# A change to a kernel

A Trainium2 kernel in Tile. Each change is traced through the code before it is run; then its result is given, and at the end why.

## The inputs

From the reference program:

~~~python
D_MODEL = 1024
BATCH = 1
SEQ = 1024
DEPTH = 2
CTX_LEN = 256
GRID_W = 64
CHUNK = 64
EPS = 1e-6
MLSTM_HEAD_DIM = 128
MLSTM_WIDTH = D_MODEL // 2
MLSTM_HEADS = MLSTM_WIDTH // MLSTM_HEAD_DIM
S5_WIDTH = D_MODEL - MLSTM_WIDTH
S5_GROUP = 16
S5_GROUPS = S5_WIDTH // S5_GROUP
S5_STATE = 64
GDN_HEAD_DIM = 128
GDN_WIDTH = D_MODEL
GDN_HEADS = GDN_WIDTH // GDN_HEAD_DIM
FFN_HIDDEN = ((8 * D_MODEL + 3 * 256 - 1) // (3 * 256)) * 256
EVEN_IN = 4 * MLSTM_WIDTH + 4 * MLSTM_HEADS + S5_WIDTH
ODD_IN = 4 * GDN_WIDTH + 4 * GDN_HEADS
kernel_name = "hybrid_mlstm_s5_gdn_prefix_dit"
~~~

The reference program's inputs, by name, type and shape:

~~~text
x: float32 [1, 1024, 1024]
c: float32 [1, 1024]
ctx: float32 [1, 256, 1024]
c_ctx: float32 [1024]
ada_w: float32 [2, 1024, 6144]
ada_b: float32 [2, 6144]
norm1_w: float32 [2, 1024]
norm2_w: float32 [2, 1024]
ffn_w1: float32 [2, 1024, 2816]
ffn_w3: float32 [2, 1024, 2816]
ffn_w2: float32 [2, 2816, 1024]
final_norm_w: float32 [1024]
ev_w_in: float32 [1, 1024, 2576]
ev_i_bias: float32 [1, 2, 4]
ev_f_bias: float32 [1, 2, 4]
ev_head_norm_w: float32 [1, 512]
ev_lam_re: float32 [1, 2, 32, 64]
ev_lam_im: float32 [1, 2, 32, 64]
ev_log_dt: float32 [1, 2, 32]
ev_b_re: float32 [1, 2, 32, 64, 16]
ev_b_im: float32 [1, 2, 32, 64, 16]
ev_c_re: float32 [1, 2, 32, 16, 64]
ev_c_im: float32 [1, 2, 32, 16, 64]
ev_d: float32 [1, 512]
ev_w_glu: float32 [1, 512, 1024]
ev_w_out: float32 [1, 1024, 1024]
od_w_in: float32 [1, 1024, 4128]
od_conv_w: float32 [1, 3, 3, 1, 3072]
od_a_log: float32 [1, 2, 8]
od_dt_bias: float32 [1, 2, 8]
od_head_norm_w: float32 [1, 1024]
od_w_out: float32 [1, 1024, 1024]
~~~

## The kernel

This version passes the check below. Parts that the changes do not touch are left out, as marked.

~~~python
from contextlib import ExitStack
import concourse.bass as bass
import concourse.tile as tile
from concourse import mybir
F32 = mybir.dt.float32
F32R = mybir.dt.float32r
BF16 = mybir.dt.bfloat16
I32 = mybir.dt.int32
AF = mybir.ActivationFunctionType
ALU = mybir.AluOpType
AX = mybir.AxisListType
PSUM = bass.MemoryType.PSUM
DRAM = bass.MemoryType.DRAM
P = 128
D = 1024
KB = D // P
NCTX = 256
NLAT = 1024
T = NCTX + NLAT
NCH = T // P
CHUNKS = [(0, 256), (256, 512), (768, 512)]
EPS = 1e-6
BIG = -1.0e30
# ... lines 24 to 30 stand in the diff
F3, F4 = 18, 12
G1, G2, G3 = 2, 2, 14
N1, N2, N3, M2 = 40, 45, 68, 12
W1, W2, NI, NJ, NP, NK, NQ, NR = 1, 2, 2, 2, 4, 2, 10, 8
self_end = object()
class Kernel:
    def __init__(self, tc, ins, out, dumps=None, stop=None):
        self.tc = tc
        self.nc = tc.nc
        self.ins = ins
        self.out = out
        self.dumps = dumps or {}
        self.stop = stop
    def dump(self, name, ap):
        if name in self.dumps:
            self.nc.sync.dma_start(out=self.dumps[name], in_=ap)
    def pool(self, name, bufs=1, space=None, st=None, other=False):
        if other:
            self.tc.swap_default_side()
            try:
                return self.pool(name, bufs, space, st)
            finally:
                self.tc.swap_default_side()
        kw = {} if space is None else {"space": space}
        if space is not DRAM:
            kw["reuse_waits"] = "tile"
        return (st or self.ctx).enter_context(self.tc.tile_pool(name=name, bufs=bufs, **kw))
    def open_banks(self, d, m, c=0):
        self.banks.close()
        self.psd = self.pool("psd", d, PSUM, st=self.banks)
        self.psm = self.pool("psm", m, PSUM, st=self.banks)
        self.psc = self.pool("psc", c, PSUM, st=self.banks) if c else None
    def tri(self, out, fill_keep, fill_else, base, chan, step, op):
        nc = self.nc
        nc.gpsimd.memset(out, fill_keep)
        nc.gpsimd.affine_select(out=out, in_=out, pattern=[[step, out.shape[-1]]], compare_op=op,
                                fill=fill_else, base=base, channel_multiplier=chan)
    def constants(self):
        nc, c = self.nc, self.const
        self.ident = c.tile([P, P], F32, name="ident")
        self.tri(self.ident, 0.0, 1.0, 0, 1, -1, ALU.not_equal)
        self.ones = c.tile([P, P], F32, name="ones")
        nc.vector.memset(self.ones, 1.0)
    def rsqrt(self, out, v, pool, shape, iters=3):
        nc = self.nc
        t = pool.tile(shape, I32, name="rs_i")
        nc.vector.tensor_scalar(out=t, in0=v.bitcast(I32), scalar1=1, scalar2=None,
                                op0=ALU.logical_shift_right)
        nc.vector.tensor_scalar(out=out.bitcast(I32), in0=t, scalar1=-1.0, scalar2=float(0x5F3759DF),
                                op0=ALU.mult, op1=ALU.add)
        a = pool.tile(shape, F32, name="rs_a")
        for _ in range(iters):
            nc.vector.tensor_tensor(out=a, in0=out, in1=out, op=ALU.mult)
            nc.vector.scalar_tensor_tensor(out=a, in0=a, scalar=-0.5, in1=v, op0=ALU.mult, op1=ALU.mult)
            nc.vector.scalar_tensor_tensor(out=out, in0=a, scalar=1.5, in1=out, op0=ALU.add, op1=ALU.mult)
    def load_w(self, w, r0, kb, cols, n=P, pool=None, place=None):
        nc = self.nc
        cols = cols if isinstance(cols, tuple) else (cols,)
        m = n * len(cols)
        raw = self.wraw.tile([P, KB * P], F32, name="w_raw")[:, :kb * m].rearrange("p (k n) -> p k n", n=m)
        for j, c in enumerate(cols):
            nc.sync.dma_start(out=raw[:, :, j * n:(j + 1) * n], in_=w[r0:r0 + kb * P, c:c + n].rearrange("(k p) n -> p k n", p=P))
        pool = pool or self.wsp
        place = place or [pool.tile([P, KB * P], F32R, name=f"w_{p}") for p in ("hi", "lo")]
        hi, lo = (t[:, :kb * m].rearrange("p (k n) -> p k n", n=m) for t in place)
        nc.scalar.copy(out=hi, in_=raw)
        self.w_lo_engine.tensor_tensor(out=lo, in0=raw, in1=hi.bitcast(F32), op=ALU.subtract)
        return hi, lo
    def mm3(self, ps, lhs, rhs, first, last):
        (lh, ll), (rh, rl) = lhs, rhs
        mm = self.nc.tensor.matmul
        mm(ps, lh, rh, start=first, stop=False)
        mm(ps, lh, rl, start=False, stop=False)
        mm(ps, ll, rh, start=False, stop=last)
# ... lines 105 to 111 stand in the diff
    def cond_vectors(self, cp):
        nc, ins = self.nc, self.ins
        rows = cp.tile([16, P], F32, name="c_rows")
        nc.sync.dma_start(out=rows[0:8], in_=ins["c"].rearrange("b (k p) -> (b k) p", p=P))
        nc.sync.dma_start(out=rows[8:16], in_=ins["c_ctx"].rearrange("(k p) -> k p", p=P))
        th = cp.tile([16, P], F32, name="c_th")
        nc.scalar.activation(out=th, in_=rows, func=AF.Tanh, scale=0.5)
        nc.vector.scalar_tensor_tensor(out=th, in0=th, scalar=1.0, in1=rows, op0=ALU.add, op1=ALU.mult)
        ps = self.psm.tile([P, 512], F32, name="c_ps", tag="pm")
        nc.tensor.transpose(ps[:, :16], th, self.ident[:16, :16])
        self.svec = self.const.tile([P, KB, 32], F32, name="svec")
        nc.vector.memset(self.svec, 0.0)
        nc.vector.tensor_scalar(out=self.svec[:, :, 0:2], in0=ps[:, :16].rearrange("p (v k) -> p k v", v=2),
                                scalar1=0.5, scalar2=None, op0=ALU.mult)
        self.mod = self.const.tile([P, 2, 48, 2], F32, name="mod")
        self.amod = self.const.tile([P, 2, 2, KB, 2], F32, name="amod")
    def cond_columns(self, cp):
        nc, ins = self.nc, self.ins
        self.adab = self.const.tile([P, 2, 48], F32, name="adab")
        for i in range(2):
            br = cp.tile([48, P], F32, name=f"b_rows{i}")
            nc.sync.dma_start(out=br, in_=ins["ada_b"][i].rearrange("(k p) -> k p", p=P))
            pb = self.psm.tile([P, 512], F32, name="b_ps", tag="pm")
            nc.tensor.transpose(pb[:, :48], br, self.ident[:48, :48])
            nc.vector.tensor_copy(self.adab[:, i], pb[:, :48])
        nr = cp.tile([64, P], F32, name="n_rows")
        nc.sync.dma_start(out=nr[0:16], in_=ins["norm1_w"].rearrange("i (k p) -> (i k) p", p=P))
        nc.sync.dma_start(out=nr[16:32], in_=ins["norm2_w"].rearrange("i (k p) -> (i k) p", p=P))
        nc.sync.dma_start(out=nr[32:36], in_=ins["ev_head_norm_w"].rearrange("i (k p) -> (i k) p", p=P))
        nc.sync.dma_start(out=nr[36:40], in_=ins["ev_d"].rearrange("i (k p) -> (i k) p", p=P))
        nc.sync.dma_start(out=nr[40:48], in_=ins["od_head_norm_w"].rearrange("i (k p) -> (i k) p", p=P))
        pn = self.psm.tile([P, 512], F32, name="n_ps", tag="pm")
        nc.tensor.transpose(pn[:, :48], nr[:48], self.ident[:48, :48])
        self.ncols = self.const.tile([P, 48], F32, name="ncols")
        nc.vector.tensor_copy(self.ncols, pn[:, :48])
        self.hnw = self.const.tile([P, 4], F32, name="hnw")
        nc.vector.tensor_scalar(out=self.hnw, in0=self.ncols[:, 32:36], scalar1=0.5, scalar2=None, op0=ALU.mult)
    def cond_steps(self, i, m):
        nc = self.nc
        w = self.ins["ada_w"][i]
        ps = self.psm.tile([P, 512], F32, name="a_ps", tag="pm")
        for k in range(KB):
            raw = self.araw.tile([P, D], F32, name="a_raw", tag="a_raw")
            self.last_load = nc.sync.dma_start(out=raw, in_=w[k * P:(k + 1) * P, m * D:(m + 1) * D]).ins
# ... lines 156 to 178 left out
    def norm_rstd(self, ssum_cols, n, scale=1.0 / D):
# ... lines 180 to 190 left out
    def norm_feed(self, key, b, x, first=0, last=KB - 1):
# ... lines 192 to 201 left out
        if b == last:
# ... lines 203 to 211 left out
    def acts(self, ci):
        n = CHUNKS[ci][1]
        pool = self.hy2 if ci == 2 else self.hy
        return tuple(pool.tile([P, KB, n], F32R, name=f"h{p}{ci}") for p in "hl")
    def norm_part(self, i, s, ci, o, n, hs, rstd=None):
# ... lines 217 to 229 left out
        last = None
        for b in range(KB):
# ... lines 232 to 235 left out
            if last is not None:
                low(b - 1, last)
            last = tmp
            yield
        low(KB - 1, last)
    side = iter(())
    def pull(self, n=1):
        for _ in range(n):
            if next(self.side, self_end) is self_end:
                return
    def set_side(self, pieces):
        for _ in self.side:
            pass
# ... lines 249 to 265 left out
    def load_x(self, hs):
# ... lines 267 to 269 left out
        junk = hs[2][1].rearrange("p k t -> p (k t)")[:, :D]
        for ci, (t0, n) in enumerate(CHUNKS):
# ... lines 272 to 275 left out
            for j in range(n // P):
                raw = self.araw.tile([P, D], F32, name="x_raw", tag="a_raw")
# ... lines 278 to 293 left out
    def even_consts(self):
        nc, c = self.nc, self.const
        self.cum = []
        for r in range(2):
            m = c.tile([P, P], F32, name=f"cum{r}")
            nc.gpsimd.memset(m, 1.0)
            nc.gpsimd.affine_select(out=m, in_=m, pattern=[[1 - 2 * r, P]], compare_op=ALU.is_ge,
                                    fill=0.0, base=0, channel_multiplier=2 * r - 1)
# ... lines 302 to 305 left out
        for r in range(2):
            f = self.small.tile([P, P], F32, name="mk_f")
            nc.gpsimd.memset(f, 0.0)
            nc.gpsimd.affine_select(out=f, in_=f, pattern=[[1 - 2 * r, P]], compare_op=ALU.is_ge,
                                    fill=BIG, base=0, channel_multiplier=2 * r - 1)
# ... lines 311 to 313 left out
    def even_select(self, c):
        nc = self.nc
        self.sel = c.tile([P, 8, P], BF16, name="g_sel")
        for r in range(2):
            for h in range(4):
                f = self.small.tile([P, P], F32, name="mk_f")
                nc.gpsimd.memset(f, 0.0)
                for b in range(2):
                    nc.gpsimd.affine_select(out=f, in_=f, pattern=[[0, P]], compare_op=ALU.not_equal, fill=1.0,
                                            base=-(64 * b + 32 * r + h), channel_multiplier=1)
                nc.gpsimd.tensor_copy(self.sel[:, r * 4 + h], f)
    def onehot(self, out, row):
        nc = self.nc
        nc.gpsimd.memset(out, 0.0)
        nc.gpsimd.affine_select(out=out, in_=out, pattern=[[0, out.shape[-1]]], compare_op=ALU.not_equal,
                                fill=1.0, base=-row, channel_multiplier=1)
# ... lines 330 to 358 left out
        for ci, (t0, n) in enumerate(CHUNKS):
# ... lines 360 to 362 left out
    def mlstm_gates(self, gk):
# ... lines 364 to 396 left out
        bp = gp.tile([P, NCH, 2, 32], F32, name="g_bp")
        lp = gp.tile([P, NCH, 2, 32], F32, name="g_lp")
        nc.vector.memset(bp, 0.0)
        nc.vector.memset(lp, 0.0)
        for r in range(2):
            nc.vector.tensor_copy(bp[:, :, r, 0:4], bcol[:, r])
# ... lines 403 to 410 left out
        for c0 in range(0, NCH, 4):
            k = min(4, NCH - c0)
            pt = self.psm.tile([P, 512], F32, name="g_pt", tag="pm")
            for c in range(k):
                nc.tensor.transpose(pt[:64, c * P:(c + 1) * P], bp[:, c0 + c].rearrange("p r x -> p (r x)"), self.ident)
# ... lines 416 to 477 left out
    def mlstm_load(self, h, t, dp, wp):
# ... lines 479 to 483 left out
        with self.tc.issue_after(self.last_load):
            load("kT", 1, dp)
            load("qT", 0, dp)
            load("so", 3, dp)
    def mlstm_states(self, h, t, dp, wp):
        nc = self.nc
        kT, vT = t["kT"], t["vT"]
# ... lines 491 to 493 left out
        for c0, k in ((0, 4), (6, 4), (4, 2)):
            pt = self.psd.tile([P, 512], F32, name="k_pt", tag="pd")
            for c in range(k):
                nc.tensor.transpose(pt[:, c * P:(c + 1) * P], kT[:, (c0 + c) * P:(c0 + c + 1) * P], self.ident)
# ... lines 498 to 518 left out
    def mlstm_weights(self, g, t, u, sp):
# ... lines 520 to 522 left out
        for c in range(k):
            sl = slice((c0 + c) * P, (c0 + c + 1) * P)
            nc.tensor.matmul(pst[:, c * P:(c + 1) * P], t["kT"][:, sl], t["qT"][:, sl], start=True, stop=True)
# ... lines 526 to 592 left out
    def mlstm_outputs(self, dp, wp, sp):
        ts = [{} for _ in range(4)]
        us = [{} for _ in self.GROUPS]
# ... lines 596 to 623 left out
    def take(gen, n):
        for _ in range(n):
            if next(gen, self_end) is self_end:
                return
            yield
    def emit(self, *streams):
        for _ in self.merge(streams):
            pass
# ... lines 632 to 638 left out
    def take(gen, n):
        for _ in range(n):
            if next(gen, self_end) is self_end:
                return
            yield
    def run_pieces(self, *streams):
        with self.tc.manual_schedule(engines={mybir.EngineType.PE}):
            for _ in self.merge(streams):
                pass
    @staticmethod
    def merge(streams):
        turns = sorted(((j + 0.5) / n, i) for i, (_, n) in enumerate(streams) for j in range(n))
        for _, i in turns:
            if next(streams[i][0], self_end) is not self_end:
                yield
        for g, _ in streams:
# ... lines 655 to 837 left out
    def s5_out_matrices(self):
# ... lines 839 to 841 left out
        with ExitStack() as s1:
# ... lines 843 to 851 left out
            for q in range(4):
                kt = p.tile([P, 240], F32, name="s5_kt", bufs=2)
                for r in range(2):
# ... lines 855 to 879 left out
                    else:
                        V.tensor_copy(kt[:, 0:112], pk[:, 0:112])
                        mid = kt[:, 112:128]
                        V.tensor_tensor(out=mid, in0=mid, in1=pk[:, 112:128], op=ALU.add)
                        V.scalar_tensor_tensor(out=mid, in0=eye, scalar=self.ncols[:, 36 + q:37 + q], in1=mid, op0=ALU.mult, op1=ALU.add)
# ... lines 885 to 893 left out
        for ub, ci in [(ub, ci) for ci in range(3) for ub in range(3)] + [(3, ci) for ci in range(3)]:
# ... lines 895 to 906 left out
    def s5_states(self, sp, tp):
# ... lines 908 to 937 left out
        for i in range(1, C):
            f0, b0, f1, b1 = fslot(i - 1), bslot(i - 1), fslot(i), bslot(i)
            t1 = tp.tile([P, 2, 16, 2], F32, name="s5_t1")
            t2 = tp.tile([P, 2, 16, 2], F32, name="s5_t2")
# ... lines 942 to 986 left out
    def entry(self, hs, mp, keep, st):
# ... lines 988 to 994 left out
        def emit(gen, n=1000):
            for _ in self.take(gen, n):
                pass
        x = self.load_x(hs)
        with ExitStack() as s1:
# ... lines 1000 to 1002 left out
            next(poles)
# ... lines 1004 to 1076 left out
    def split_y(self, k, ci, y, scale=None, engine=None):
# ... lines 1078 to 1086 left out
        for ci in self.ys:
# ... lines 1088 to 1096 left out
    def out_proj(self, i, w_out, chunks, first, after, begun, places):
        nc = self.nc
        ys = self.ys
        for ci in chunks:
# ... lines 1101 to 1110 left out
        def block(d, w, ci, mid=0):
            update(d, ci, self.dense(w, lambda k: (ys[ci][0][:, k], ys[ci][1][:, k]), KB, CHUNKS[ci][1], mid=mid))
        half = KB // 2
        with self.in_pe_order():
            for d, (w, ps) in enumerate(begun):
                for ci in chunks:
                    for _ in self.out_products(w, {ci: ps[ci]}, (KB - 1,)):
                        pass
# ... lines 1119 to 1126 left out
        for ci in chunks:
            for d in range(half, KB):
                block(d, ws[d - half], ci, 1 if d == half else 2)
                self.pull(1 if d == half else 2)
# ... lines 1131 to 1133 left out
    def ffn(self, i, chunks, hs, w0, st, cond, unit, after, ready):
# ... lines 1135 to 1141 left out
        def up(m, w, mid=0):
            gh = gp.tile([P, nt], F32R, name="g_hi")
            gl = gp.tile([P, nt], F32R, name="g_lo")
            for ci in chunks:
                t0, n = CHUNKS[ci][0] - T + nt, CHUNKS[ci][1]
                rhs = lambda k: (hs[ci][0][:, k], hs[ci][1][:, k])
                p1 = self.dense(w[0], rhs, KB, n, mid=mid)
                self.pull(mid)
                p3 = self.dense(w[1], rhs, KB, n, mid=4 * mid)
                self.pull(5 * mid)
# ... lines 1152 to 1166 left out
        def down(ms, last):
            nw = 4 if len(ms) < 3 else 2
            load = lambda d0, place=None: self.load_w(w2, ms[0] * P, len(ms), d0 * P, n=nw * P, place=place)
            if not last:
# ... lines 1171 to 1180 left out
            for ci in chunks:
                n = min(unit, CHUNKS[ci][1])
                for o in range(0, CHUNKS[ci][1], n):
                    for d in range(KB):
# ... lines 1185 to 1188 left out
                        self.pull((0, 1, 0, 1, 2, 2, 2, 2)[d])
# ... lines 1190 to 1192 left out
        up(0, w0, 1)
        self.set_side(iter(()))
        self.order.close()
        def more(m):
            up(m, self.ffn_load(i, m))
            for _ in range(8 if m == 1 else 4):
                next(cond, None)
# ... lines 1200 to 1205 left out
    def layer0(self):
# ... lines 1207 to 1273 left out
        places = ([wr.tile([P, KB * P], F32R, name=f"w_{p}") for p in ("hi", "lo")] for _ in range(KB // 2))
        self.hs = self.out_ffn(0, w_out, (0, 1, 2), begun, places, wst.close, [(0, 5)] + [(1, m) for m in range(6)], self.layer1_norm,
                               lambda: self.early_w.append(self.load_w(self.ins["od_w_in"][0], 0, KB, 0 if self.early_w else D)))
    def out_ffn(self, i, w_out, chunks, begun, places, between, cond, after, ready=lambda: None):
# ... lines 1278 to 1282 left out
        hs, hn = {}, {}
# ... lines 1284 to 1286 left out
        w0 = []
        self.order = ExitStack()
        self.out_proj(i, w_out, chunks, lambda: w0.extend(self.ffn_load(i, 0)), norm2, begun, places)
        between()
        with ExitStack() as s0:
            if cond:
                self.araw = self.pool("araw", 2, st=s0, other=True)
            self.ffn(i, chunks, hs, w0, s0, self.cond_many(cond), 512 if i == 0 else 256, lambda ci, o, n: after(ci, o, n, hn), ready)
# ... lines 1295 to 1303 left out
    def odd_consts(self, c, kp):
# ... lines 1305 to 1307 left out
        self.sel3 = kp.tile([P, 20, P], BF16, name="sel3")
        s1 = ExitStack()
        with s1:
# ... lines 1311 to 1313 left out
            for b in (0, 64, 96):
                nc.gpsimd.affine_select(out=f, in_=f, pattern=[[-1, 20], [0, P]], compare_op=ALU.not_equal,
                                        fill=1.0, base=-b, channel_multiplier=1)
            nc.vector.tensor_copy(self.sel3, f)
            m = self.om = {}
            def tri(name, parts):
                f = t.tile([P, P], F32, name="m_f")
                nc.gpsimd.memset(f, 1.0)
                for p0, p1, up in parts:
                    s = 1 if up else -1
                    nc.gpsimd.affine_select(out=f[p0:p1], in_=f[p0:p1], pattern=[[s, P]], compare_op=ALU.is_ge,
                                            fill=0.0, base=-s * p0, channel_multiplier=-s)
# ... lines 1326 to 1372 left out
    def gdn_gate_rows(self, hs, w, ci, mid=0):
        t0, n = CHUNKS[ci]
        ps = self.dense(w, lambda k: (hs[ci][0][:, k], hs[ci][1][:, k]), KB, n, mid=mid)
# ... lines 1376 to 1414 left out
        self.gdec = gk.tile(S, F32, name="dg_dec")
        nc.scalar.activation(out=self.gdec, in_=self.gtot, func=AF.Exp)
        gED = gk.tile([P, 8, 2, 2, NCH], F32, name="dg_ED")
        self.gE, self.gD = gED[:, :, 0], gED[:, :, 1]
        self.gED = gED
        self.gpre = gk.tile([P, 8, 3, 2, NCH], F32, name="dg_pre")
        col, row, end = (self.gpre[:, :, a].rearrange("p h r c -> p r c h") for a in (0, 1, 2))
        for r in range(2):
            nc.vector.tensor_tensor(out=col[:, r], in0=self.lnb[:, r], in1=self.gcum[:, r], op=ALU.subtract)
            nc.scalar.copy(out=row[:, r], in_=self.gcum[:, r])
            nc.vector.tensor_tensor(out=end[:, r], in0=col[:, r], in1=self.gtot[:, r], op=ALU.add)
        self.gF = gk.tile([P, 8, 8], F32, name="dg_F")
        self.hw1 = gk.tile([P, 8], F32, name="dg_hw")
        tmp.close()
    def conv_taps(self):
        nc = self.nc
        self.wcv = self.const.tile([P, 24, 9], F32, name="wcv")
        for q in range(3):
            rows = self.wraw.tile([P, KB * P], F32, name="w_raw")
            nc.sync.dma_start(out=rows[:9], in_=self.ins["od_conv_w"][0].rearrange("a b o n -> (a b o) n")[:, q * D:(q + 1) * D])
            pt = self.psm.tile([P, 512], F32, name="cv_pt", tag="pm")
            for b in range(KB):
                nc.tensor.transpose(pt[:, b * 9:b * 9 + 9], rows[:9, b * P:(b + 1) * P], self.ident[:9, :9])
            nc.vector.tensor_copy(self.wcv[:, q * KB:(q + 1) * KB].rearrange("p b t -> p (b t)"), pt[:, :72])
    def conv_images(self, st):
        nc = self.nc
        cp = self.pool("cv", 1, st=st)
        self.img = []
        for i in range(2):
            g = cp.tile([P, 18, 66], F32, name=f"img{i}")
            l = cp.tile([P, NCTX + 2], F32, name=f"row{i}")
            nc.gpsimd.memset(g, 0.0)
            nc.gpsimd.memset(l, 0.0)
            self.img.append((g, l))
        self.nimg = 0
    def conv_input(self, hs, w, img, chunks, mid=0):
        nc = self.nc
        g, l = img
        for ci in chunks:
            t0, n = CHUNKS[ci]
            ps = self.dense(w, lambda k: (hs[ci][0][:, k], hs[ci][1][:, k]), KB, n, mid=mid)
            if ci == 0:
                nc.scalar.copy(out=l[:, 1:1 + NCTX], in_=ps)
# ... lines 1458 to 1465 stand in the diff
        if blk not in self.early:
            w = self.load_w(self.ins["od_w_in"][0], 0, KB, w0)
            self.conv_input(hs, w, img, (0, 1, 2) if with_ctx else (1, 2), mid=mid)
        wc = lambda i: self.wcv[:, blk, i:i + 1]
        off = NCTX if with_ctx else 0
        units = [(out[:, 0:NCTX], (NCTX,), {i: l[:, i - 3:i - 3 + NCTX] for i in (4, 3, 5)})] if with_ctx else []
        for hf in range(2):
            taps = {}
            for i in (4, 0, 1, 2, 3, 5, 6, 7, 8):
                dy, dx = divmod(i, 3)
                taps[i] = g[:, 8 * hf + dy:8 * hf + dy + 8, dx:dx + 64]
            units.append((out[:, off + 512 * hf:off + 512 * hf + 512], (8, 64), taps))
        for o, shape, taps in units:
            n = o.shape[-1]
            acc = self.psc.tile([P, 512], F32, name="cv_acc", tag="pc")[:, :n]
            a = acc.rearrange("p (r c) -> p r c", c=64) if len(shape) == 2 else acc
            for i, src in taps.items():
                if i == 4:
                    nc.scalar.activation(out=a, in_=src, func=AF.Copy, scale=wc(4))
                else:
                    nc.vector.scalar_tensor_tensor(out=a, in0=src, scalar=wc(i), in1=a, op0=ALU.mult, op1=ALU.add)
            th = pool.tile([P, 512], F32, name="cv_th")
            nc.scalar.activation(out=th[:, :n], in_=acc, func=AF.Tanh, scale=0.5)
            nc.vector.scalar_tensor_tensor(out=o, in0=th[:, :n], scalar=1.0, in1=acc, op0=ALU.add, op1=ALU.mult)
            next(self.base, None)
    def to_tokens(self, src, nch, dst, ssq, pool):
        nc = self.nc
        for c0 in range(0, nch, 4):
            k = min(4, nch - c0)
            with self.tc.high_priority(offset=HP):
                pt = self.psm.tile([P, 512], F32, name="tt_ps", tag="pm")
                for c in range(k):
                    nc.tensor.transpose(pt[:, c * P:(c + 1) * P], src[:, (c0 + c) * P:(c0 + c + 1) * P], self.ident)
                if dst is not None:
                    t = pool.tile([P, 512], F32, name="tt_t")
                    nc.scalar.copy(out=t[:, :k * P], in_=pt[:, :k * P])
                    nc.sync.dma_start(out=dst[:, c0:c0 + k].rearrange("p c d -> p (c d)"), in_=t[:, :k * P])
                if ssq is not None:
                    sq = pool.tile([P, P], F32, name="tt_sq", bufs=1)
                    for c in range(k):
                        nc.scalar.activation(out=sq, in_=pt[:, c * P:(c + 1) * P], func=AF.Square, accum_out=ssq[:, c0 + c:c0 + c + 1])
            yield
    def gdn_gate(self, hs, hw, ci, qp, n=1):
        nc = self.nc
# ... lines 1510 to 1516 stand in the diff
            nc.sync.dma_start(out=self.z_dr[h, :, t0 - NCTX:t0 - NCTX + nt], in_=zz)
    def gdn_gate_w(self, h):
        return self.load_w(self.ins["od_w_in"][0], 0, KB, 3 * D + h * P)
    LATE = 6
    def gdn_project(self, hs, h, tp, qp, kp):
        last = h == 7
        kqv = [None] * 3
        def start():
# ... lines 1525 to 1531 stand in the diff
        if last:
            start()
        self.conv_block(hs, h * P, h, qT, False, qp)
        kqv[1] = qT
# ... lines 1536 to 1542 stand in the diff
        self.conv_block(hs, 2 * D + h * P, 16 + h, vT, True, qp)
        kqv[2] = vT
    def gdn_keys(self, h, kqv, pool, qp):
        nc = self.nc
        kT = kqv[0]
        if h == 7:
            for _ in range(L1):
                yield
        NQ = NCH + self.LCH
        e3 = pool.tile([P, 3, 2, NCH], F32, name="d_e3")
        ssq = pool.tile([P, NQ], F32, name="d_ss")
        lkq = pool.tile([P, NQ], F32, name="d_lkq")
        ks, qs = slice(0, NCH), slice(NCH, NQ)
        ei3, rows = self.ei3[h % 2], self.rows3[h % 2]
        def logs(sl):
            nc.vector.tensor_scalar(out=ssq[:, sl], in0=ssq[:, sl], scalar1=0.25, scalar2=EPS, op0=ALU.mult, op1=ALU.add)
            self.log_half(lkq[:, sl], ssq[:, sl], -0.6931471805599453, pool, NQ)
        def factors():
            lkb = lkq[:, ks].unsqueeze(1)
            nc.vector.tensor_tensor(out=e3.rearrange("p a r c -> p (a r) c"), in0=self.gpre[:, h].rearrange("p a r c -> p (a r) c"),
                                    in1=lkb.to_broadcast([P, 6, NCH]), op=ALU.add)
            for o, n in ((0, 1), (64, 2)):
                nc.scalar.copy(out=ei3[:, o:o + 32 * n].rearrange("p (b x) -> p b x", x=32)[:, :, :20],
                               in_=e3[:, 1].rearrange("p r c -> p (r c)").unsqueeze(1).to_broadcast([P, n, 20]))
            nc.scalar.activation(out=self.gED[:, h], in_=e3[:, 1:3], func=AF.Exp)
        def eps_factor():
            lq = lkq[:, qs]
            nc.vector.tensor_tensor(out=lq, in0=lkq[:, 2:NCH], in1=lq, op=ALU.subtract)
            nc.scalar.activation(out=self.gF[:, h], in_=lq, func=AF.Exp, scale=2.0)
        together = kqv[1] is not None
        if h == 0:
            for _ in range(K0):
                yield
        yield from self.to_tokens(kT, NCH, self.kt_dr[h], ssq[:, ks], qp)
        if together:
            qT = kqv[1]
            yield from self.to_tokens(qT, self.LCH, None, ssq[:, qs], qp)
            with self.tc.high_priority(offset=HP):
                logs(slice(0, NQ))
                factors()
                eps_factor()
        else:
            with self.tc.high_priority(offset=HP):
                logs(ks)
                factors()
        ej = e3[:, 0]
        for _ in range(K1 if together else Y1):
# ... lines 1590 to 1597 left out
        for _ in range(Y2):
# ... lines 1599 to 1601 left out
        if not together:
            for _ in range(L2):
                yield
            qT = kqv[1]
            yield from self.to_tokens(qT, self.LCH, None, ssq[:, qs], qp)
# ... lines 1607 to 1609 left out
        for c0 in (2, 6):
            for r in range(2):
# ... lines 1612 to 1614 left out
                e = qp.tile([P, 512], F32, name="d_qE")
# ... lines 1616 to 1620 left out
        for c0, k in ((0, 2), (2, 4), (6, 4)):
            gm = []
            cs = slice(c0, c0 + k)
            for r in range(2):
# ... lines 1625 to 1628 left out
                e = qp.tile([P, 512], F32, name=f"d_e{r}")
# ... lines 1630 to 1632 left out
            yield
            pk = self.psm.tile([P, 512], F32, name="d_pk", tag="pm")
            for c in range(k):
                sl = slice((c0 + c) * P, (c0 + c + 1) * P)
                nc.tensor.matmul(pk[:, c * P:(c + 1) * P], kT[:, sl], kT[:, sl], start=True, stop=True)
            ca = qp.tile([P, 4, P], F32, name="d_ca")[:, :k]
            caf = ca.rearrange("p c t -> p (c t)")
            nc.gpsimd.tensor_tensor(out=caf, in0=gm[0][:, :k * P], in1=gm[1][:, :k * P], op=ALU.add)
            nc.vector.scalar_tensor_tensor(out=caf, in0=pk[:, :k * P], scalar=-1.0, in1=caf, op0=ALU.mult, op1=ALU.mult)
            nc.sync.dma_start(out=self.ca_dr[h, :, cs], in_=ca)
            for b in range(4):
                nc.sync.dma_start(out=self.bl_dr[b, h, cs].rearrange("c j i -> j c i"), in_=ca[32 * b:32 * b + 32, :, 32 * b:32 * b + 32])
            if c0 >= 2:
                pq = self.psm.tile([P, 512], F32, name="d_pq", tag="pm")
                for c in range(k):
                    cc = c0 + c
                    nc.tensor.matmul(pq[:, c * P:(c + 1) * P], kT[:, cc * P:(cc + 1) * P], qT[:, (cc - 2) * P:(cc - 1) * P], start=True, stop=True)
                for r in range(2):
                    a = gm[r]
                    nc.vector.tensor_tensor(out=a, in0=pq, in1=a, op=ALU.mult)
                    nc.sync.dma_start(out=self.at_dr[h, r, :, c0 - 2:c0 - 2 + k].rearrange("p c t -> p (c t)"), in_=a)
            yield
        while kqv[2] is None:
            yield
        if not together:
            for _ in range(K2):
                yield
        yield from self.to_tokens(kqv[2], NCH, self.v_dr[h], None, qp)
    def base_prepare(self, pool):
        nc = self.nc
        self.bx = pool.tile([P, 3, 32, 32], F32, name="b_x")
        nc.vector.memset(self.bx[:, 0], 0.0)
        self.bm = pool.tile([P, 32, 32], BF16, name="b_m")
        f = self.bx[:, 1]
        nc.gpsimd.memset(f, 1.0)
        for b in range(4):
            s = -1 if b % 2 == 0 else 1
            fb = f[32 * b:32 * b + 32]
            nc.gpsimd.affine_select(out=fb, in_=fb, pattern=[[-s, 32], [s, 32]], compare_op=ALU.is_ge, fill=0.0, base=0, channel_multiplier=0)
        nc.gpsimd.tensor_copy(self.bm, f)
    def gdn_base(self, h0, nh, pool):
        nc = self.nc
        x = self.bx[:, 0]
        for b in range(4):
# ... lines 1677 to 1685 stand in the diff
                    e.tensor_tensor(out=tv, in0=x[:, 0:j, j:j + 1].to_broadcast([P, j, m]), in1=x[:, j:j + 1, j + 1:].to_broadcast([P, j, m]), op=ALU.mult)
                    d = x[:, 0:j, j + 1:]
                else:
                    tv = tv.rearrange("p (i k) -> p i k", k=j)
                    e.tensor_tensor(out=tv, in0=x[:, j + 1:, j:j + 1].to_broadcast([P, m, j]), in1=x[:, j:j + 1, 0:j].to_broadcast([P, m, j]), op=ALU.mult)
                    d = x[:, j + 1:, 0:j]
                e.tensor_tensor(out=d, in0=d, in1=tv, op=ALU.add)
            yield
        diag = lambda v: self.bx[:, v].rearrange("p j i -> p (j i)")[:, ::33]
        nc.vector.memset(diag(0), 1.0)
        xt, rt = self.bx[:, 1], self.bx[:, 2]
        nc.vector.tensor_tensor(out=xt, in0=x.rearrange("p j i -> p i j"), in1=self.bm, op=ALU.mult)
        nc.vector.tensor_tensor(out=rt, in0=x, in1=xt.rearrange("p i j -> p j i"), op=ALU.subtract)
        nc.vector.memset(diag(2), 1.0)
        for b in range(4):
            nc.sync.dma_start(out=self.bo_dr[b, h0:h0 + nh].rearrange("h c v j i -> (h c) v j i"), in_=self.bx[32 * b:32 * b + 10 * nh])
    def gdn_places(self):
        (a0, b0), (a1, b1) = (tuple(h.bitcast(F32).rearrange("p k t -> p (k t)") for h in self.acts(ci)) for ci in (0, 1))
        n = NCH * P
        cube = lambda t, k: t.rearrange("p (c t) -> p c t", c=k)
        self.c0 = a1[:, :3 * n].rearrange("p (c v t) -> p c v t", v=3, t=P)
        self.oz = [cube(t[:, :n], NCH) for t in (a0, b0)]
        rest = [b1[:, 512 * i:512 * i + 512] for i in range(8)] + [a0[:, n:n + 512], b0[:, n:n + 512]]
        self.inv = {nm: [cube(t, 4) for t in rest[2 * i:2 * i + 2]] for i, nm in enumerate(("q", "r1", "r2", "w1", "c1"))}
        for nm, t, o in (("c1", a1, 3 * n), ("w1", a0, n + 512), ("r2", b0, n + 512)):
            self.inv[nm].insert(0, cube(t[:, o:o + 2 * P], 2))
        for t in (self.c0, *self.oz):
            self.nc.gpsimd.memset(t, 0.0)
    def gdn_load_blocks(self, h):
        nc = self.nc
        for b in range(4):
            nc.sync.dma_start(out=self.c0[32 * b:32 * b + 32, :, :, 32 * b:32 * b + 32], in_=self.bo_dr[b, h].rearrange("c v j i -> j c v i"))
        for b in range(4):
            o = 32 * (b ^ 1)
            nc.sync.dma_start(out=self.oz[0][32 * b:32 * b + 32, :, o:o + 32], in_=self.ca_dr[h, 32 * b:32 * b + 32, :, o:o + 32])
    def gdn_load_halves(self, h):
        for b in range(2):
            o = 64 * (1 - b)
            self.blocks_dma = self.nc.sync.dma_start(out=self.oz[1][64 * b:64 * b + 64, :, o:o + 64], in_=self.ca_dr[h, 64 * b:64 * b + 64, :, o:o + 64])
    def gdn_load(self, h, dp):
        t = {}
        for nm, n, src in (("vt", T, self.v_dr[h].rearrange("p c d -> p (c d)")), ("kt", T, self.kt_dr[h].rearrange("p c d -> p (c d)")), ("kT", T, self.k_dr[h]),
                           ("q0", NLAT, self.q_dr[h, 0]), ("q1", NLAT, self.q_dr[h, 1]), ("at0", NLAT, self.at_dr[h, 0].rearrange("p c t -> p (c t)")),
                           ("at1", NLAT, self.at_dr[h, 1].rearrange("p c t -> p (c t)"))):
# ... lines 1730 to 1734 left out
    def gdn_inverse(self, h, t=None):
# ... lines 1736 to 1739 left out
        st = [{} for _ in range(3)]
# ... lines 1741 to 1752 left out
        def right(g, lv):
# ... lines 1754 to 1768 left out
            elif t:
# ... lines 1770 to 1796 left out
    def gdn_recur(self, h, t, rp):
        nc = self.nc
        kT, Y = t["kT"], t["Y"]
# ... lines 1800 to 1809 left out
        for i in range(NCH):
# ... lines 1811 to 1815 left out
            else:
                pk, rr = banks("e_pk"), tiles("e_rr")
                for r, c in enumerate(cc):
                    nc.tensor.matmul(pk[r], kT[:, sl[r]], S[r], start=True, stop=True)
# ... lines 1820 to 1827 left out
            last = i == NCH - 1
            for r, c in enumerate(cc):
                if not last:
# ... lines 1831 to 1844 left out
            late = [lambda r=r, c=c, u=u[r], last=last: nc.tensor.matmul(place(c), at[r][:, c - 2], u, start=False, stop=last)
                    for r, c in enumerate(cc)] if out else []
            if not last:
# ... lines 1848 to 1894 left out
    def layer1(self):
# ... lines 1896 to 1904 left out
        self.bo_dr = dr.tile([4, 8, NCH, 3, 32, 32], F32, name="bo_dr")
        hs = self.hs
        s1 = ExitStack()
        self.conv_images(s1)
        self.early = (8, 0)
        w = self.early_w
        sg = ExitStack()
        wg = self.gdn_gate_weights(self.pool("dgr", 1, st=sg))
        self.conv_input(hs, w[0], self.img[0], (0, 1))
        self.pull(1)
        self.conv_input(hs, w[1], self.img[1], (1,))
        self.pull(1)
        self.gdn_gate_rows(hs, wg, 0, 9)
        self.gdn_gate_rows(hs, wg, 1)
        self.conv_input(hs, w[0], self.img[0], (2,))
        self.conv_input(hs, w[1], self.img[1], (2,))
        self.gdn_gate_rows(hs, wg, 2)
        self.order.close()
        self.xst.close()
        sc, sb = ExitStack(), ExitStack()
        gk = self.pool("dg", 1, st=sc, other=True)
        self.gdn_gates(gk)
        sg.close()
        oc = self.pool("oc", 1, st=sc, other=True)
        kp = self.pool("dk", 1, st=s1)
        self.odd_consts(oc, kp)
        bp = self.pool("db", 1, st=sb, other=True)
        self.base_prepare(bp)
        order = ExitStack()
        order.enter_context(self.in_pe_order())
        self.open_banks(3, 3, 2)
        with s1:
            qp = self.pool("dq", 2, st=s1)
            tp = self.pool("dT", 1, st=s1)
            self.rows3 = []
            for i in range(2):
                t = kp.tile([P, P], BF16, name=f"rows3_{i}")
                nc.vector.memset(t, 0.0)
                self.rows3.append(t)
            self.ei3 = []
            for i in range(2):
                t = kp.tile([P, P], F32, name=f"ei3_{i}")
                nc.vector.memset(t, 0.0)
# ... lines 1948 to 1960 stand in the diff
            self.gdn_load_blocks(0)
            self.gdn_load_halves(0)
            inverse = self.gdn_inverse(0)
            n = G2
            for j, x in enumerate(hw):
                self.gdn_gate(hs, [x], 2, qp, n)
                if j == 0:
                    self.set_side(inverse)
                    n = G3
            self.set_side(iter(()))
        self.h2st.close()
        self.open_banks(4, 4)
        self.gdn_heads(bp, sb)
        order.close()
        self.out_ffn(1, self.w_out, (1, 2), self.begun, self.out_places, self.between, [], self.final)
        self.set_side(iter(()))
        self.order.close()
        self.xst.close()
        self.h2st.close()
        sc.close()
        self.fst.close()
    def gdn_heads(self, bp, sb):
        nc = self.nc
        nc.vector.tensor_scalar(out=self.hw1, in0=self.ncols[:, 40:48], scalar1=0.5, scalar2=None, op0=ALU.mult)
        self.nc.vector.tensor_scalar(out=self.gF, in0=self.gF, scalar1=EPS / (0.5 * 128.0 ** -0.5) ** 2, scalar2=None, op0=ALU.mult)
        self.w_out = w_out = self.ins["od_w_out"][0]
        sf, sl = ExitStack(), ExitStack()
        fp = self.pool("ef", 1, st=sf)
        rp = self.pool("er", 2, st=sl)
        d1 = self.pool("eb", 1, st=sl)
        s6 = ExitStack()
        d0 = self.pool("ea", 1, st=s6)
        base = self.base
        t = self.gdn_load(0, d0)
        self.gdn_masks(t, range(3), True)
        finish = iter(())
        for h in range(8):
            with self.tc.high_priority(offset=HP):
                next(finish, None)
            if h < 7:
                with self.tc.issue_after(self.blocks_dma.ins):
                    tn = self.gdn_load(h + 1, (d0, d1)[(h + 1) % 2])
                if h == 1:
                    for _ in base:
                        pass
                    base = self.gdn_base(6, 2, bp)
                    with self.tc.issue_after(tn["dma"].ins):
                        next(base)
# ... lines 2009 to 2035 left out
            while True:
                with self.tc.high_priority(offset=HP):
                    n = next(recur, None)
                if n is None:
                    break
                for _ in range(n):
                    next(fill, None)
                if h == 0 or 2 <= h <= 4:
                    next(base, None)
            for _ in fill:
                pass
# ... lines 2047 to 2049 left out
        for _ in base:
            pass
        with self.tc.high_priority(offset=HP):
            next(finish)
        self.hy = left
        places = []
        for ci in (1, 0):
# ... lines 2057 to 2061 left out
        for d in (1, 2):
            w = ws[1] if d == 1 else self.load_w(w_out, 0, KB, 2 * P, place=places.pop())
            ps = {ci: self.out_bank(ci, d == 1) for ci in (1, 2)}
            for _ in self.out_products(w, ps, range(KB - 1)):
                pass
            if d == 1:
                for _ in finish:
                    pass
# ... lines 2070 to 2072 left out
        def between():
# ... lines 2074 to 2077 left out
            self.finw = self.fin.tile([P, D], F32, name="fin_w", bufs=1)
            nc.sync.dma_start(out=self.finw, in_=self.ins["final_norm_w"].rearrange("(o n) -> o n", o=1).to_broadcast([P, D]))
        self.between = between
    def final(self, ci, o, n, _):
# ... lines 2082 to 2084 left out
        for j in range(n // P):
            ot = self.fin.tile([P, D], F32, name="fin_o")
# ... lines 2087 to 2103 left out
def kernel(**inputs):
# ... lines 2105 to 2113 left out
    out = nc.dram_tensor("out_0_dram", (1, NLAT, D), F32, kind="ExternalOutput").ap()
# ... lines 2115 to 2118 left out
~~~

## The check

Each version is built for the chip and then run in the instruction-level simulator with its race detector on. The run must end, and the outputs must be finite and agree with the reference within bounds. A version can fail by a data race, a semaphore race, a deadlock, NaN or inf, wrong values, a read of memory that it has not written, or a refusal by the build. The simulator fills memory that was never written with NaN and refuses most reads of bytes that still belong to an earlier tile. Tile gives a tile its slot at its first write; tiles of one tag take their slots in the order in which the code first writes them, while other ready work may be reordered; a deadlock over slots is found when the kernel is built. The race detector takes semaphore waits and drains, with what follows from them, as order. Queue order serves between TensorE's matmuls and transposes, except in the row-tile case below; on another engine it does not order a compute instruction's write after an earlier compute instruction's read, whatever the distance. It also counts as data races, when nothing orders them, two engines on one PSUM bank and 32-partition quadrant, reads included; two matmuls from different row tiles of one tiling mode into one bank and quadrant; and two Pool instructions in which different Q7 cores both read or both write the same 16 partitions, the cores being counted from each operand's start partition. A wait on an engine's compute instruction covers its earlier compute instructions. Most reads of SBUF or PSUM bytes last written under another tensor's name are refused, padding included.

## Change 1, to the kernel above

~~~diff
--- before.py
+++ after.py
@@ -24,7 +24,7 @@
 FFN = 2816
 HP = 400
 Y1, Y2 = 6, 2
-K0, K1, K2 = 3, 3, 3
+K0, K1, K2 = 4, 7, 3
 R0, R1, R2, R3 = 3,1,1,2
 F1, F2 = 20,8
 L1, L2 = 4,2
@@ -105,7 +105,9 @@
     def dense(self, w, rhs, kb, n, c0=0, order=None, mid=0):
         ps = self.psd.tile([P, 512], F32, name="pd")
         for j, k in enumerate(order or range(kb)):
-            if mid and j == kb // 2:
+            if isinstance(mid, tuple):
+                self.pull(mid.count(j))
+            elif mid and j == kb // 2:
                 self.pull(mid)
             self.mm3(ps[:, :n], (w[0][:, k, c0:c0 + P], w[1][:, k, c0:c0 + P]), rhs(k), j == 0, j == kb - 1)
         return ps[:, :n]
@@ -1458,8 +1460,8 @@
             else:
                 r0 = 1 + (t0 - NCTX) // 64
                 nc.scalar.copy(out=g[:, r0:r0 + n // 64, 1:65], in_=ps.rearrange("p (r c) -> p r c", c=64))
-            self.pull(mid)
-    def conv_block(self, hs, w0, blk, out, with_ctx, pool, mid=1):
+            self.pull(len(mid) - 1 if isinstance(mid, tuple) else mid)
+    def conv_block(self, hs, w0, blk, out, with_ctx, pool, mid=(3, 5)):
         nc = self.nc
         g, l = img = self.img[self.nimg % 2]
         self.nimg += 1
@@ -1510,7 +1512,7 @@
         t0, nt = CHUNKS[ci]
         for h, w in hw:
             ps = self.dense(w, lambda k: (hs[ci][0][:, k], hs[ci][1][:, k]), KB, nt, mid=n)
-            self.pull(n)
+            self.pull(len(n) - 1 if isinstance(n, tuple) else n)
             zz = qp.tile([P, 512], F32, name="cv_th")
             nc.scalar.activation(out=zz, in_=ps, func=AF.Tanh, scale=0.5)
             nc.vector.scalar_tensor_tensor(out=zz, in0=zz, scalar=1.0, in1=ps, op0=ALU.add, op1=ALU.mult)
@@ -1525,7 +1527,7 @@
             self.set_side(self.gdn_keys(h, kqv, kp, qp))
             self.pull()
         kT = tp.tile([P, T], F32, name="d_fT", bufs=3)
-        self.conv_block(hs, D + h * P, 8 + h, kT, True, qp, 2 if last else 1)
+        self.conv_block(hs, D + h * P, 8 + h, kT, True, qp, (2, 3, 5, 6) if last else (3, 5))
         kqv[0] = kT
         self.nc.sync.dma_start(out=self.k_dr[h], in_=kT)
         qT = tp.tile([P, NLAT], F32, name="d_qT", bufs=2)
@@ -1536,7 +1538,7 @@
         if h < self.LATE:
             w = self.gdn_gate_w(h)
             for ci in (1, 2):
-                self.gdn_gate(hs, [(h, w)], ci, qp)
+                self.gdn_gate(hs, [(h, w)], ci, qp, (3, 5))
         vT = tp.tile([P, T], F32, name="d_fT", bufs=3)
         if not last:
             start()
@@ -1677,9 +1679,9 @@
             nc.sync.dma_start(out=x[32 * b:32 * b + 10 * nh], in_=self.bl_dr[b, h0:h0 + nh].rearrange("h c j i -> (h c) j i"))
         yield
         for j in range(1, 31):
-            for r, e in ((0, nc.vector), (1, nc.gpsimd)):
+            e, m = nc.vector, 31 - j
+            for r in range(2):
                 t = pool.tile([P, 256], F32, name=f"b_t{r}")
-                m = 31 - j
                 tv = t[:, :j * m]
                 if r == 0:
                     tv = tv.rearrange("p (k i) -> p k i", i=m)
@@ -1948,13 +1950,13 @@
                 self.ei3.append(t)
             self.base = iter(())
             for h in range(8):
-                if h == 4:
+                if h == 3:
                     self.base = self.gdn_base(0, 3, bp)
+                if h == 7:
+                    for _ in self.base:
+                        pass
+                    self.base = self.gdn_base(3, 3, bp)
                 self.gdn_project(hs, h, tp, qp, kp)
-            for _ in self.base:
-                pass
-            self.base = self.gdn_base(3, 3, bp)
-            next(self.base)
             hw = [(h, self.gdn_gate_w(h)) for h in range(self.LATE, 8)]
             self.gdn_gate(hs, hw, 1, qp, G1)
             self.gdn_places()
~~~

### Trace

1. The diff, hunk by hunk.
 - Constants: K0 3→4, K1 3→7. These are yield counts in `gdn_keys`.
 - `dense`: a tuple `mid` pulls the side generator at each listed j, between products into a `psd` bank.
 - `conv_input`: pulls `len(mid) - 1` after each chunk. `conv_block` defaults to (3, 5).
 - `gdn_gate`: the same treatment of n.
 - `gdn_project`: the k convolution takes (3, 5), or (2, 3, 5, 6) for head 7. The gates take (3, 5).
 - `gdn_base`: both halves now run on VectorE. Tags b_t0 and b_t1 stay, and so do the shapes.
 - `layer1`: base(0,3) is installed at h == 3 instead of 4. Base(3,3) is installed at h == 7, before the project call. The drain and first `next` after the loop are gone.

2. Tuple arithmetic. With (3, 5), `mid.count(j)` is 1 at j=3 and at j=5, so a dense gives 2 pulls and the tail gives 1, 3 per chunk. An int 1 gave 2 per chunk. For (2, 3, 5, 6) it is 4 + 3 = 7 per chunk. Integer callers such as G1=2 still reach the `elif`, and `mid=0` pulls nothing. No type error arises.

3. Base on VectorE. For j=1, m=30, tv is 30 elements. For j=15, m=16, it is 240. For j=30, m=1, it is 30. All fit in 256. Operands start at partition 0 in SBUF, so no two inputs differ in quadrant. Within one j, r=0 writes x[0:j, j+1:] while r=1 reads x[j+1:, j] and x[j, 0:j] and writes x[j+1:, 0:j]. These are disjoint regions, and Tile supplies the semaphores for tile accesses. Moving work off GpSimd removes cross-engine pairs and adds none.

4. Slots under the denser pulls. `d_fT` has three slots: kT(2), vT(2), kT(3). vT(3) is first written after `start()`, whose `set_side` runs `for _ in self.side: pass` and finishes keys(2), so kT(2) has had its last reader. `d_qT` has two: qT(3) coexists with qT(2), and qT(4) comes after the drain. No slot cycle appears.

5. Head 7. `start()` precedes the q convolution, with pull 1. Chunks 1 and 2 give pulls 2–7. L1=4 yields, so `together` is evaluated on pull 5, while `kqv[1]` is still None; the not-together branch is taken. Its later use of `kqv[1]` follows 3 token yields, Y1=6, Y2=2 and L2=2 if those loops yield, well past pull 7. `while kqv[2] is None: yield` guards vT. This place holds.

6. Earlier base: what does base(0,3) read, and who has written it? Its first step is `in_=self.bl_dr[b, h0:h0 + nh]` with h0=0, nh=3, so it reads heads 0, 1 and 2, all ten chunks. The writer is `gdn_keys(h)`, through `out=self.bl_dr[b, h, cs]` for cs = 0:2, 2:6, 6:10. The generator body starts at the first `next(self.base, None)`, which is at the end of the first unit of a `conv_block`.

7. State at h == 3. keys(2) was installed by `start()` in project(2), just before its v convolution. It is forcibly finished only by `start()` in project(3), which comes after the k and q convolutions of head 3. The first `next(self.base, None)` comes in head 3's k convolution, ahead of that drain. At the old h == 4, keys(2) had already been drained. So only the pull count can save the new position.

8. Pulls given to keys(2) before that `next`: 1 in `start()`; v convolution of head 2, chunks 0, 1, 2, 3×3 = 9; k convolution of head 3, 3×3 = 9, all in `conv_input` before the units. The total is 19.

9. Yields in keys(2) before the last bl_dr write. `kqv[1]` is set, so `together` holds. `to_tokens(kT, 10)` yields at c0=0, 4, 8: 3. `to_tokens(qT, LCH)` with 8 latent chunks: 2, making 5. `range(K1 ...)` gives 7 if its body is one yield: 12. `range(Y2)` gives 2 likewise: 14. The bodies at 1590 and 1599 are left out; the names and the parallel K0, L1, L2 loops indicate yields. The `(2, 6)` loop may add more in hidden lines; take 0 as the most favourable. The chunk loop yields before and after each write block: group (0,2) reaches 16, group (2,4) reaches 18, and the yield before group (6,4) is number 19. The write for chunks 6:10 therefore happens on pull 20 at the earliest. Only 19 have occurred.

10. With the old K1=3 the same count would be 4 lower, and the raised K1 pushes the write later. So the sync DMA reading `bl_dr[b, 0:3]` is traced before `bl_dr[b, 2, 6:10]` is written. Any hidden yield in the `(2, 6)` loop makes more chunks missing. Tile orders accesses by the order in which they are traced: the later write becomes a write after read, and nothing makes the read wait for data. Those DRAM bytes have no writer under the name bl_dr, since each head has its own region.

11. Consequence: partitions 32b+26..32b+29 of x (head 2, chunks 6–9) take never-written data, and the first j=1 multiply consumes it. The result is NaN, or a refusal of the read. It is no race, because Tile orders the pair in the wrong direction.

12. Base(3,3) at h == 7: heads 3–5 are needed, and keys(5) was drained by `start()` in project(6), so it is safe. Base(0,3) takes 1 + 30 yields plus the tail, 32 steps. Heads 3–6 give 4×(3+2+3) = 32, and the drain at h == 7 covers any rest. `bo_dr` for head 0 is thus written before `gdn_load_blocks(0)`.

13. Weighing. One fault stands: base(0,3) reads head 2's diagonal blocks before keys(2) writes the last group. It rests on the left-out bodies of the K1 and Y2 loops being yields, which is likely; the margin is one pull at best and wider with hidden yields. If it fails, the read of unwritten DRAM is met first, with NaN as the neighbouring label. The forecast is a failure by an unwritten read.

Verdict before the run: it reads memory that it has not written, or goes out of bounds (chance of passing: 17 in 100).

### Result

The version produced NaN or inf.

~~~text
NonfiniteError: bl_dr_15044 has 8192 nan elements, 26.666666666666668%
~~~

## Trying a fix

Steps 6 to 10 found it. The first load from `bl_dr[b, h0:h0 + nh]` covers 30 × 1024 elements; 8192 are eight chunks, so head 2 lacks groups (2, 4) and (6, 4), implying extra yields in left-out lines. The base must start after `start()` in head 3 drains `gdn_keys(2)`.

~~~diff
--- before.py
+++ after.py
@@ -1526,4 +1526,6 @@
         def start():
             self.set_side(self.gdn_keys(h, kqv, kp, qp))
+            if h == 3:
+                self.base = self.first_base
             self.pull()
         kT = tp.tile([P, T], F32, name="d_fT", bufs=3)
@@ -1952,5 +1954,5 @@
             for h in range(8):
                 if h == 3:
-                    self.base = self.gdn_base(0, 3, bp)
+                    self.first_base = self.gdn_base(0, 3, bp)
                 if h == 7:
                     for _ in self.base:
~~~

`set_side` exhausts `gdn_keys(2)` before `self.base` is replaced, so all `bl_dr` writes of heads 0 to 2 precede the first read. The base still starts in head 3. It then gets 3 + 3 × 8 = 27 steps before head 7 drains the rest. The base of heads 3 to 5 starts after `gdn_keys(5)` ended. The changed order of VectorE work could expose a slot or ordering fault, but none is visible, so passing is likely. Chance of passing: 88 in 100.

The patched version passed the check.

The pass confirms that starting `gdn_base(0, 3, bp)` behind head 3's `start()` ends the NaN; the patched version was not run on a chip. The patch cures the order and keeps the start in head 3. It gives up five base steps, in head 3's k and q convolutions. Draining `self.side` in `layer1` before that head would also serve by the code, untried. The extra yields inferred lie in left-out lines.

## Why change 1 failed

The rule comes from the trace order: Tile makes a read wait only for writes that the code issued before it. No semaphore can bring the load behind a write that `gdn_keys` has yet to issue. In the kernel before the change the base was installed at `h == 4`, after head 3's `start()` had drained keys(2). A chip would be harmed too: the DMA would load whatever DRAM held, and wrong blocks would enter the inverse (not run).

The trace in hindsight. Steps 7 to 10 decided it: 19 pulls against a last write on pull 20 at the earliest. The cause is right.

Step 11 is false on extent: "head 2, chunks 6–9" and "32b+26..32b+29". Eight blocks are missing, so likely chunks 2–9, partitions 32b+22 to 32b+29. Step 13 is false in "the read of unwritten DRAM is met first": the checker reported NaN in `bl_dr`, which step 13 held only as the neighbour.

Step 9 took the hidden `(2, 6)` loop as 0 yields, and guessed the K1 and Y2 bodies. Group (2, 4) would then be written on pull 18, yet it is missing, so there are likely two or three more yields in left-out lines. The failing run settles the doubt about the margin. The patched version no longer depends on that count.

To carry over. When a consumer generator is installed earlier, find the line that drains its producer and check that it comes before the consumer's first `next`; if only pull counts stand between them, count yields against pulls.
